# A change to a kernel

A Trainium2 kernel in raw Bass. Each change is traced through the code before it is run; then its result is given, and at the end why.

## The inputs

From the reference program:

~~~python
D_MODEL = 2048
BATCH = 1
SEQ = 256
DEPTH = 1
MEM_LEN = 256
CHUNK = 64
EPS = 1e-6
GLA_HEADS = 4
GLA_DK = D_MODEL // 16
GLA_DV = D_MODEL // 8
GLA_QK = GLA_HEADS * GLA_DK
GLA_V = GLA_HEADS * GLA_DV
GLA_RANK = 16
GLA_TAU = 16.0
GDN_HEADS = 8
GDN_DK = D_MODEL // 16
GDN_DV = D_MODEL // 16
GDN_QK = GDN_HEADS * GDN_DK
GDN_V = GDN_HEADS * GDN_DV
CONV_W = 4
XA_HEADS = 4
XA_DH = D_MODEL // 8
XA_W = XA_HEADS * XA_DH
N_BRANCH = 3
D_FF = ((8 * D_MODEL // 3 + 255) // 256) * 256
IN_SIZES = (GLA_QK, GLA_QK, GLA_V, GLA_RANK, GLA_V,
            2 * GDN_QK + GDN_V, GDN_HEADS, GDN_HEADS, GDN_V,
            XA_W, N_BRANCH * D_MODEL)
W_IN_COLS = sum(IN_SIZES)
kernel_name = "hybrid_gla_gdn_memxattn_macaron"
_drawn_inputs = setup_inputs
def setup_inputs(seed: int = 0) -> dict:
    key = jax.random.key(seed)
    ks = iter(list(jax.random.split(key, 40)))
    L = DEPTH
    def dense(shape, fan_in):
        return jax.random.normal(next(ks), shape, jnp.float32) * (fan_in ** -0.5)
    def gain(n):
        return 1.0 + 0.02 * jax.random.normal(next(ks), (L, n), jnp.float32)
    x = jax.random.normal(next(ks), (BATCH, SEQ, D_MODEL), jnp.float32)
    mem = jax.random.normal(next(ks), (BATCH, MEM_LEN, D_MODEL), jnp.float32)
    dt = jnp.exp(jax.random.uniform(next(ks), (L, GDN_HEADS), jnp.float32,
                                    jnp.log(1e-3), jnp.log(1e-1)))
    gdn_dt_bias = dt + jnp.log(-jnp.expm1(-dt))
    gdn_a_log = jnp.log(jax.random.uniform(next(ks), (L, GDN_HEADS), jnp.float32, 1.0, 16.0))
    return {
        "x": x,
        "mem": mem,
        "n_ffn1_pre": gain(D_MODEL),
        "w_ffn1_gu": dense((L, D_MODEL, 2 * D_FF), D_MODEL),
        "w_ffn1_down": dense((L, D_FF, D_MODEL), D_FF),
        "n_ffn1_post": gain(D_MODEL),
        "n_mix_pre": gain(D_MODEL),
        "w_in": dense((L, D_MODEL, W_IN_COLS), D_MODEL),
        "gla_w_lr2": dense((L, GLA_RANK, GLA_QK), GLA_RANK),
        "gla_b_lr": 0.1 * jax.random.normal(next(ks), (L, GLA_QK), jnp.float32),
        "gla_norm": gain(GLA_DV),
        "gdn_conv": dense((L, CONV_W, 2 * GDN_QK + GDN_V), CONV_W),
        "gdn_a_log": gdn_a_log,
        "gdn_dt_bias": gdn_dt_bias,
        "gdn_norm": gain(GDN_DV),
        "mem_norm": gain(D_MODEL),
        "w_mem_kv": dense((L, D_MODEL, 2 * XA_W), D_MODEL),
        "w_up_gla": dense((L, GLA_V, D_MODEL), GLA_V),
        "w_up_gdn": dense((L, GDN_V, D_MODEL), GDN_V),
        "w_up_xa": dense((L, XA_W, D_MODEL), XA_W),
        "w_out": dense((L, D_MODEL, D_MODEL), D_MODEL),
        "n_mix_post": gain(D_MODEL),
        "n_ffn2_pre": gain(D_MODEL),
        "w_ffn2_gu": dense((L, D_MODEL, 2 * D_FF), D_MODEL),
        "w_ffn2_down": dense((L, D_FF, D_MODEL), D_FF),
        "n_ffn2_post": gain(D_MODEL),
    }
def setup_inputs(seed=0):
    import zlib
    import numpy as np
    out = dict(_drawn_inputs(seed))
    spreads = {}
    factors = {'n_ffn1_pre': 2.868,
     'n_ffn1_post': 4.085,
     'gla_norm': 132.684,
     'gdn_norm': 132.445,
     'mem_norm': 29.717,
     'n_mix_post': 3.944,
     'n_ffn2_pre': 18.825,
     'n_ffn2_post': 93.76,
     'gla_b_lr': 2.807}
    for name, (base, spread) in spreads.items():
        noise = np.random.default_rng([zlib.crc32(name.encode()), seed]).standard_normal(out[name].shape)
        drawn = base * np.exp(spread * noise) if base else spread * noise
        out[name] = __import__('jax').numpy.asarray(drawn.astype(out[name].dtype))
    for name, factor in factors.items():
        out[name] = (out[name] * factor).astype(out[name].dtype)
    return out
~~~

## The kernel

This version passes the check below. Parts that the changes do not touch are left out, as marked.

~~~python
import math
import concourse.bass as bass
from concourse import mybir
from contextlib import ExitStack
D = 2048
SEQ = 256
P = 128
NT = SEQ // P
D_FF = ((8 * D // 3 + 255) // 256) * 256
CW = 512
UK = 2
RING = 4
RAW = 2 * RING
LOOK = RING
EPS = 1e-6
GLA_H, GLA_DK, GLA_DV = 4, D // 16, D // 8
GLA_TAU = 16.0
GDN_H, GDN_D = 8, D // 16
XA_H, XA_D = 4, D // 8
GLA_QK, GLA_V, RANK = GLA_H * GLA_DK, GLA_H * GLA_DV, 16
GDN_W = GDN_H * GDN_D
XA_W = XA_H * XA_D
TAPS = 4
NEG = -1e30
IN_GQ = 0
IN_GK = IN_GQ + GLA_QK
IN_GV = IN_GK + GLA_QK
IN_LR = IN_GV + GLA_V
IN_GR = IN_LR + RANK
IN_DQ = IN_GR + GLA_V
IN_DK = IN_DQ + GDN_W
IN_DV = IN_DK + GDN_W
IN_B = IN_DV + GDN_W
IN_A = IN_B + GDN_H
IN_DZ = IN_A + GDN_H
IN_XQ = IN_DZ + GDN_W
IN_GATE = IN_XQ + XA_W
KT_D = D // P
KT_F = D_FF // P
KT_O = GLA_V // P
U_D, U_F, U_O = KT_D // UK, KT_F // UK, KT_O // UK
N_GU = D_FF // CW
NG = 4
PHASES = [("gu1", N_GU * 2 * U_D), ("down1", 4 * U_F), ("mem", 4 * U_D), ("proj", NG * 4 * U_D),
          ("gates0", 6 * U_D), ("up0", 6 * U_O), ("gates1", 6 * U_D), ("up1", 6 * U_O),
          ("out", 4 * U_D), ("gu2", N_GU * 2 * U_D), ("down2", 4 * U_F)]
CHUNKS = {"gu1": 2 * N_GU, "down1": 4, "mem": 4, "proj": 4 * NG, "gates0": 6, "up0": 6, "gates1": 6,
          "up1": 6, "out": 4, "gu2": 2 * N_GU, "down2": 4}
UB, QB = {}, {}
_u = _q = 0
for _name, _n in PHASES:
    UB[_name], QB[_name] = _u, _q
    _u += _n
# ... lines 54 to 60 stand in the diff
SUBST = 28
STEP_AT = ([0, 1, None, 2, 3, SPLIT_SUMS, 4, 5, None] + list(range(6, 14)) + [SUBST] + list(range(14, 26)) + 32 * [None])
BLOCK = 16
OUT_UNIT, IN_UNIT = 16, 18
LEVELS = (4, 5, 6)
TAKE_AT = [U_D - 1, 2 * U_D - 1, STEP_AT.index(22) + 2, 4 * U_D - 1, 5 * U_D - 1, 6 * U_D - 1]
T_X, T_U, T_M3, T_H2 = 0, 4, 8, 9
R_X, R_MEM, R_D1, R_H1, R_OUT, R_H2, R_D2 = range(7)
LOADED = 48
NORMS = [(R_X, None), (R_MEM, None), (R_D1, None), (R_H1, None), (R_OUT, 0), (R_OUT, 1), (R_H2, None), (R_D2, 0), (R_D2, 1)]
SKEW = RING
QUADS = U_D
TURN_AT, UPPER_AT, LOWER_AT = 4, 11, 12
SEVEN_AT = (2, 4, 6)
N7 = len(SEVEN_AT)
DOWN_AT = (4, 7, 10, 13, 16, 19)
D7 = len(DOWN_AT)
SIDES_AHEAD = 3
SPLIT_SMALL = 20
ONCE = {"act_once": ("wsm_hi", "small_T_ready", "small_out", "tanh_b", "lrT_ready", "softplus", "exp_g", "exp_rest"),
        "pe_once": ("small_done", "small_rows", "lrT_done", "gsum_done"),
        "dve_once": ("wsm_lo", "beta", "a_bias", "softplus_sum", "logdecay", "g_hi", "g_lo", "g_out", "g_rest", "neg_beta", "eye")}
ACT_GROUP = ("qexp_ready", "dec_ready", "xq_ready", "sq_ready", "sq_hi", "rn_log", "rn_ready", "xa_exp",
             "kb_ready", "probT_ready", "xa_hi", "gqk_ready", "lsl_ready", "bias_c", "gxe_ready", "wT_ready", "attx_ready",
             "state_ready", "gsq_ready", "osq_ready", "gln", "oln", "grn_ready", "orn_ready")
LOG_SCALE = -0.5 * math.log(GDN_D)
def hybrid_layer(nc, a, out, h_dram, mk_dram, mv_dram):
    fp32 = mybir.dt.float32
    f32r = mybir.dt.float32r
    u32 = mybir.dt.uint32
    ALU = mybir.AluOpType
    ACT = mybir.ActivationFunctionType
    AXX = mybir.AxisListType.X
    ds = bass.ds
    with ExitStack() as ctx:
        def sb(name, shape, dt=fp32):
            return ctx.enter_context(nc.sbuf_tensor(name, shape, dt))
        def overlay(*groups):
            made = {}
            most, size = 0, {fp32: 4, f32r: 4, mybir.dt.bfloat16: 2}
            for group in groups:
                total = 0
                with ExitStack() as c:
                    for name, shape, dt in group:
                        made[name] = c.enter_context(nc.sbuf_tensor(name, shape, dt))
                        n = size[dt]
                        for s in shape[1:]:
                            n *= s
                        total += -(-n // 32) * 32
                most = max(most, total)
            sb("held_" + groups[0][0][0], [P, most // 4])
            return made
        sems = {}
        def sem(name):
            if name not in sems:
                sems[name] = ctx.enter_context(nc.semaphore(name))
            return sems[name]
        def once(name):
            for of, names in ONCE.items():
                if name in names:
                    return sem(of), names.index(name) + 1
        def in_group(name, g=0):
            if name in ACT_GROUP:
                return sem("act_group"), g * len(ACT_GROUP) + (ACT_GROUP.index(name) + 1)
            return sem(name), g + 1
        whi = sb("whi", [P, RING, UK, CW], f32r)
        ov = overlay([("raw", [P, RAW, UK, CW], fp32)], [("wlo", [P, RAW, UK, CW], f32r)])
        raw, wlo = ov["raw"], ov["wlo"]
        ov = overlay(
            [("act_hi", [P, KT_F, SEQ], f32r), ("act_lo", [P, KT_F, SEQ], f32r)],
            [("u_hi", [P, KT_D, SEQ], f32r), ("u_lo", [P, KT_D, SEQ], f32r),
             ("o_hi", [P, 3, KT_O, SEQ], f32r), ("o_lo", [P, 3, KT_O, SEQ], f32r),
             ("msum", [P, NT, CW], fp32), ("mtmp", [P, NT, CW], fp32)],
            [("below", [P, 2 * KT_D, SEQ], fp32), ("mkn", [P, NT, CW], fp32), ("mvn", [P, NT, CW], fp32),
             ("mkT", [P, 4, SEQ], fp32), ("wsm", [P, KT_D, 32], fp32), ("wsm2", [P, KT_D, 64], f32r),
             ("small_T", [64, SEQ], fp32)],
            [("below_post", [P, 80, SEQ], fp32), ("post_a", [P, 2, CW], fp32)],
            [("res_mix", [P, NT, D], fp32), ("post_mix", [P, D], fp32)],
            [("vec", [4 * KT_D + 4, P], fp32), ("convn", [TAPS * 24, P], fp32)],
            [("below_sh", [P, KT_F - 4, SEQ], fp32), ("side_hi", [P, 8, P], f32r),
             ("below_sl", [P, KT_F - 4, SEQ], fp32), ("side_lo", [P, 8, P], f32r)])
        side_hi, side_lo = ov["side_hi"], ov["side_lo"]
# ... lines 143 to 183 left out
        nat, res, pr, yr, gates = (ov[k] for k in ("nat", "res", "pr", "yr", "gates"))
# ... lines 185 to 257 left out
        def side_tile(s, m):
            n = 3 * s + m
            return (side_hi[:, n, :], side_lo[:, n, :]) if n < 8 else (last_side[0][:, :], last_side[1][:, :])
        def side_parts():
            two = lambda v: v[:, 0:6, :].rearrange("p (s m) n -> p s m n", m=3)
            return ((two(side_hi), two(side_lo), side[:, 0:2, 0:3, :]),
                    (side_hi[:, 6:8, :], side_lo[:, 6:8, :], side[:, 2, 0:2, :]),
# ... lines 265 to 310 left out
            return sem("rows_swapped"), 256 * (r + 1)
# ... lines 312 to 496 left out
                pl.wait_ge(sem("rows_turned"), r + 1)
# ... lines 498 to 604 left out
        def _(pe):
# ... lines 606 to 651 left out
                                                        (lo, whi[:, (j0 + j) % RING]))):
                                ins = nc.tensor.matmul(acc[:, par, t, :], x[:, UK * j + k, t * P:(t + 1) * P],
                                                       w[:, k, :], start=False,
                                                       stop=j == count - 1 and k == UK - 1 and m == 2)
                        if t == 1:
                            ins.then_inc(unit_used, 1)
                            if after is not None:
                                after(j - (count - SKEW))
                    if t == 0:
                        ins.then_inc(sem("first_half"), 1)
            def transposed(tq, src, pair, free=0):
                if not isinstance(tq, int) or tq - free > 0:
                    pe.wait_ge(t_lo, half_tiles(tq - free))
                v = mix[:, 2 * pair:2 * pair + 2, :].rearrange("p b (k s) -> p (b k) s", s=SEQ)
                for blk in range(4):
                    for t in range(NT):
                        ins = nc.tensor.transpose(v[:, blk, t * P:(t + 1) * P], src[:, t, blk * P:(blk + 1) * P], ident)
                ins.then_inc(t_done, 1)
            def gu(f, i, first):
                base, q = UB[f"gu{f + 1}"], QB[f"gu{f + 1}"] // 2
                def between(j):
                    if first and j < U_D - 1:
                        pe.wait_ge(t_lo, half_tiles((T_X, T_H2)[f]) + j + 2)
                    if first and f == 0 and j == U_D:
                        pe.wait_ge(sem("vecs_in"), 5 * 16)
                        nc.tensor.transpose(mix[:, 3, 0:4 * KT_D + 4], vec[:, :], ident[0:4 * KT_D + 4, 0:4 * KT_D + 4])
                        nc.tensor.transpose(mix[:, 3, P:P + TAPS * 24], convn[:, :],
                                            ident[0:TAPS * 24, 0:TAPS * 24]).then_inc(sem("vecT_done"), 1)
                if first:
                    front(f, q)
                    pe.wait_ge(t_lo, half_tiles((T_X, T_H2)[f]) + SKEW + 1)
                for half in range(2):
                    chunk(at(base, i, 2 * U_D, half * U_D), half * U_D, U_D, x_hi, x_lo, half, q + i, between,
                          skip=SKEW if first and half == 0 else 0)
            def products(bank, sides, weights, start, stop):
                for m, (a, b) in enumerate(((0, 0), (0, 1), (1, 0))):
                    ins = nc.tensor.matmul(bank, sides[a], weights[b], start=start and m == 0, stop=stop and m == 2)
                return ins
            def pair_stage(f, i, count, n_of, x_hi, x_lo, seven_at, side_of):
                qa = QB[f"gu{f + 1}"] // 2
                freed = {(0, 0): (sem("gate_row"), rows_at(f, i, 0)), (0, 1): (acc_out[0], qa + i),
                         (1, 0): (sem("up_row"), rows_at(f, i, 0)), (1, 1): (acc_out[1], qa + i)}
                def eight(q):
                    for c in range(2):
                        j = 2 * q + c
                        pe.wait_ge(lo_ready, n_of(j) + 1)
                        if q == U_F - 2 and c == 0:
                            pe.wait_ge(sem("act_lo"), (f + 1) * N_GU + 1)
                        for t in range(NT):
                            if q == 0:
                                pe.wait_ge(*freed[c, t])
                            for k in range(UK):
                                rows, cols = UK * q + k, slice(t * P, (t + 1) * P)
                                ins = products(acc[:, c, t, :], (x_hi[:, rows, cols], x_lo[:, rows, cols]),
                                               (whi[:, j % RING, k, :], wlo[:, j % RAW, k, :]),
                                               q == 0 and k == 0, q == count - 1 and k == UK - 1)
                            if q == count - 1 and t == 0:
                                ins.then_inc(sem("row_done"), 1)
                        ins.then_inc(unit_used, 1)
                def seven(q, s):
                    g, u = 2 * q, 2 * q + 1
                    first, last = s == 0, s == len(seven_at) - 1
                    x = lambda k, cols: (x_hi[:, UK * q + k, cols], x_lo[:, UK * q + k, cols])
                    w = lambda j, k: (whi[:, j % RING, k, :], wlo[:, j % RAW, k, :])
                    total = lambda m: (wsum_hi[:, m, :], wsum_lo[:, m, :])
                    pe.wait_ge(lo_ready, n_of(g) + 1)
                    products(mix[:, 0, :], x(0, TOP), w(g, 0), first, last)
                    products(acc[:, 0, 0, :], x(1, TOP), w(g, 1), False, False).then_inc(unit_used, 1)
                    pe.wait_ge(lo_ready, n_of(u) + 1)
                    products(mix[:, 3, :], side_of(s, 1), w(u, 0), first, last)
                    products(acc[:, 1, 0, :], side_of(s, 2), w(u, 1), False, False).then_inc(unit_used, 1)
                    pe.wait_ge(sem("sum_lo"), sevens(f, i, s, 1, 1))
                    products(mix[:, 1, :], side_of(s, 3), total(0), first, last)
                    products(mix[:, 2, :], side_of(s, 0), total(1), first, last)
                    products(acc[:, 0, 1, :], x(1, BOTTOM), total(2), False, False).then_inc(sem("sum_used"), 1)
                for q in range(count):
                    if q in seven_at:
                        seven(q, seven_at.index(q))
                    else:
                        eight(q)
# ... lines 732 to 741 stand in the diff
            def down_pairs(f):
                base = UB[f"down{f + 1}"]
                def side_of(s, m):
                    if m == 1:
                        pe.wait_ge(sem("down_lo"), f * D7 + s + 1)
                    return down_hi[:, s, m, :], down_lo[:, s, m, :]
                pe.wait_ge(sem("act_lo"), (f + 1) * N_GU)
                pair_stage(f, N_GU, U_F, lambda j: base + j, act_hi, act_lo, DOWN_AT, side_of)
            def first_rows(f, c):
                if f == 0:
                    pe.wait_ge(sem(f"x_in{c}"), 16)
                else:
                    pe.wait_ge(sem("h_first"), c + 1)
                v = mix[:, 2 * c:2 * c + 2, :].rearrange("p b (k s) -> p (b k) s", s=SEQ)
                for blk in range(4):
                    ins = nc.tensor.transpose(v[:, blk, 0:P], nat[:, 0, c * CW + blk * P:c * CW + (blk + 1) * P], ident)
                ins.then_inc(sem("first_done"), 1)
            def second_rows(f, c):
                if f == 0:
                    pe.wait_ge(sem(f"x_in{4 + c}"), 16)
                else:
                    pe.wait_ge(sem("h_ready"), 4 + c + 1)
                v = mix[:, 2 * c:2 * c + 2, :].rearrange("p b (k s) -> p (b k) s", s=SEQ)
                for blk in range(4):
                    ins = nc.tensor.transpose(v[:, blk, P:2 * P], nat[:, 1, c * CW + blk * P:c * CW + (blk + 1) * P], ident)
                ins.then_inc(t_done, 1)
            def norm_chunk(f, c):
                if f == 0:
                    pe.wait_ge(sem(f"x_in{c}"), 16)
                else:
                    pe.wait_ge(sem("h_ready"), 4 + c + 1)
                transposed((T_X, T_H2)[f] + c, nat[:, :, c * CW:(c + 1) * CW], c % 2, min(c, 1))
            def down(f):
                base, q = UB[f"down{f + 1}"], QB[f"down{f + 1}"] // 2
                down_pairs(f)
                for i in (1,):
                    for half in range(2):
                        last = (f, i, half) == (1, 1, 1)
                        chunk(at(base, i, 2 * U_F, half * U_F), (2 * i + half) * U_F, U_F, act_hi, act_lo, half, q + i,
                              skew=SKEW if last else 0)
                        if last:
                            back(at(base, i, 2 * U_F, half * U_F), (2 * i + half) * U_F, U_F, act_hi, act_lo, half)
            def memory():
                base, q = UB["mem"], QB["mem"] // 2
                def between(j):
                    j += 2 * U_D * i
                    if j in (3, 5, 7, 9):
                        c = (j - 3) // 2
                        pe.wait_ge(sem("h_ready"), c + 1)
                        transposed(T_U + c, nat[:, :, c * CW:(c + 1) * CW], c % 2, min(c, 1))
                pe.wait_ge(sem("rows_lo"), R_MEMORY + 4)
                for i in range(2):
                    for half in range(2):
                        chunk(at(base, i, 2 * U_D, half * U_D), half * U_D, U_D, x_hi, x_lo, half, q + i, between)
            def small_steps(j):
                if j == 0:
                    pe.wait_ge(*once("wsm_lo"))
                    for k in range(KT_D):
                        for m, x in enumerate((u_hi, u_lo)):
                            ins = nc.tensor.matmul(mix[0:64, 0, 0:SEQ], wsm2[:, k, :], x[:, k, :],
                                                   start=k == 0 and m == 0, stop=k == KT_D - 1 and m == 1)
                    ins.then_inc(once("small_done")[0], 1)
                if j == 1:
                    pe.wait_ge(*once("small_T_ready"))
                    for t in range(NT):
                        ins = nc.tensor.matmul(mix[:, 1, t * 32:(t + 1) * 32], small_T[:, t * P:(t + 1) * P], fold[:, :],
                                               start=True, stop=True)
                    ins.then_inc(once("small_rows")[0], 1)
                if j == 3:
                    pe.wait_ge(*once("small_out"))
                    for t in range(NT):
                        ins = nc.tensor.transpose(mix[0:RANK, 1, t * P:(t + 1) * P], small[:, t, 0:RANK], ident)
                    ins.then_inc(once("lrT_done")[0], 1)
                if j == 7:
                    pe.wait_ge(*once("logdecay"))
                    av = st[:, 0].rearrange("p t h -> p (t h)")
                    nc.tensor.matmul(mix[:, 2, 0:16], tri[:, :], av, start=True, stop=True)
                    nc.tensor.matmul(mix[:, 2, 16:32], ones[:, :], av, start=True, stop=True).then_inc(once("gsum_done")[0], 1)
            def mixer_steps(slot, g):
                j = STEP_AT[slot]
# ... lines 822 to 1024 left out
        def _(ac):
# ... lines 1026 to 1158 left out
            def down(f):
                n0, q = UB[f"down{f + 1}"], QB[f"down{f + 1}"] // 2
                def tasks(j):
                    if j == 8 and i == 0:
                        upper_act((f + 1) * N_GU - 1, act_hi[:, KT_F - 4:KT_F, :])
                    if f == 0 and j + 2 * U_F * i in MEM_AT:
                        c = MEM_AT.index(j + 2 * U_F * i)
                        ac.wait_ge(sem(f"res_in{c % 2}"), 16 * (c // 2 + 1))
                        squares(R_MEM, c, res[:, c % 2])
                    if f == 0 and j + 2 * U_F * i - MEM_TIME in MEM_AT:
                        c = MEM_AT.index(j + 2 * U_F * i - MEM_TIME)
# ... lines 1170 to 1471 left out
        def _(ve):
# ... lines 1473 to 1536 left out
            def gu(f, i, first):
                n0, q = UB[f"gu{f + 1}"], QB[f"gu{f + 1}"] // 2
                k = (R_X, R_H2)[f]
                def tasks(j):
# ... lines 1541 to 1548 left out
                    if j == 15:
# ... lines 1550 to 1554 left out
                        ins.then_inc(sem("side_lo"), 1)
# ... lines 1556 to 1726 left out
            def down(f):
                n0, q = UB[f"down{f + 1}"], QB[f"down{f + 1}"] // 2
                def tasks(j):
# ... lines 1730 to 1735 left out
                    if f == 0 and j + 2 * U_F * i in MEM_AT:
                        c = MEM_AT.index(j + 2 * U_F * i)
                        ve.wait_ge(sem(f"res_in{c % 2}"), 16 * (c // 2 + 1))
                        turn_rows(turned, res[:, c % 2], sem("rows_turned"))
                    if f == 0 and j + 2 * U_F * i - MEM_TIME in MEM_AT:
                        c = MEM_AT.index(j + 2 * U_F * i - MEM_TIME)
# ... lines 1742 to 1744 left out
                    if f == 0 and j + 2 * U_F * i == MEM_AT[3] + 1:
# ... lines 1746 to 2034 left out
                turn_rows(m_turned, msum, sem("rows_turned"))
# ... lines 2036 to 2048 left out
                                ve.wait_ge(sem("rows_turned"), R_MIXED + n)
# ... lines 2050 to 2142 left out
~~~

## The check

Each version is built for the chip and then run in the instruction-level simulator with its race detector on. The run must end, and the outputs must be finite and agree with the reference within bounds. A version can fail by a data race, a semaphore race, a deadlock, NaN or inf, wrong values, a read of memory that it has not written, or a refusal by the build. The simulator fills memory that was never written with NaN and refuses most reads of bytes that still belong to an earlier tile.

## Change 1, to the kernel above

~~~diff
--- before.py
+++ after.py
@@ -54,7 +54,7 @@
     _q += CHUNKS[_name]
 N_UNITS = _u
 SPLIT_SUMS = 27
-MEM_AT, MEM_TIME = (46, 56, 66, 76), 9
+MEM_AT, MEM_TIME = (45, 54, 63, 72), 9
 M_TIME = 7
 R_MEMORY, R_MIXED = 0, 4
 OUT_AT, LAST_OUT_AT = 11, 42
@@ -732,10 +732,11 @@
             def quads(f, i):
                 base = UB[f"gu{f + 1}"]
                 def side_of(s, m):
+                    if s == 0 and m == 1:
+                        pe.wait_ge(sem("side_lo"), f + 1)
                     if m == 3:
                         return tuple(v[:, UK * SEVEN_AT[s], BOTTOM] for v in (x_hi, x_lo))
                     return side_tile(s, m)
-                pe.wait_ge(sem("side_lo"), f + 1)
                 if f == 0:
                     pe.wait_ge(sem("vecT_ready"), 3)
                 pair_stage(f, i, QUADS, lambda j: at(base, i, 2 * U_D, j), x_hi, x_lo, SEVEN_AT, side_of)
~~~

### Trace

1. The diff, in order.
 - `MEM_AT` goes from (46, 56, 66, 76) to (45, 54, 63, 72), with `MEM_TIME` still 9. It sets the slots in `down(0)` where ScalarE and VectorE handle memory chunks c = 0..3. Touched: `res[:, c % 2]`, `turned`, `res_in0/1`, `rows_turned` and `rows_swapped`.
 - In `quads`, the PE wait on `side_lo` >= f + 1 moves from before `pair_stage` into `side_of`, under s == 0 and m == 1. Touched: `side_hi`, `side_lo`, `last_side`.

2. Slot range. D_FF = 5632, so KT_F = 44, U_F = 22 and 2·U_F = 44. The slot number is j + 44·i. Starts become i = 1, j = 1, 10, 19, 28; finishes (start + 9) become 54, 63, 72, 81, which are j = 10, 19, 28, 37. The task at `MEM_AT[3] + 1` becomes slot 73. All are below 88. Is any chunk dropped? No, every slot exists within i = 1.

3. The moved PE wait. `seven(2, 0)` issues products on `mix[:, 0, :]` and `acc[:, 0, 0, :]` from x and w alone, then evaluates `side_of(s, 1)`. That argument is computed before its matmul is emitted, so the wait precedes it. `side_of(s, 2)`, then 3, then 0 follow. Tiles 0 and 2 are therefore read after the wait, and s = 1, 2 follow on the same queue. No side tile is read ahead of the wait.

4. Did the old wait also protect a bank or a weight slot? The q = 0 and q = 1 trips are `eight`; they wait on `lo_ready` per unit and, at q = 0, on `freed[c, t]` for all four acc halves. Bank `mix[:, 3]`, which held the vector transposes, is still preceded by `vecT_ready` >= 3 for f = 0. VectorE increments `side_lo` at its j == 15 task in `gu`, so the count does not depend on these PE units if that task lies in the first column block; its guard is partly unprinted. The `mix[:, 0]` product now precedes the `side_lo` wait, but it still follows a `lo_ready` wait for a later unit of the VectorE stream. This hunk shows no fault.

5. Order of the memory tasks, old timing. VectorE: slot 46 turns chunk 0, 55 finishes 0, 56 turns 1, 65 finishes 1, 66 turns 2, 75 finishes 2, 76 turns 3, 85 finishes 3. Each finish comes one slot before the next start.

6. New timing. Slot 45 turns 0. At slot 54 both tests hold: 54 is `MEM_AT[1]`, and 54 − 9 = 45 is `MEM_AT[0]`. In program order the first `if` is the start: `ve.wait_ge(sem("res_in1"), 16)`, then `turn_rows(turned, res[:, 1], sem("rows_turned"))`. Only then comes the block with c = 0, the finish. Slots 63 and 72 repeat this with (2, 1) and (3, 2); slot 81 finishes 3 alone.

7. Does `turned` have a slot per chunk? The call passes plain `turned` each time, while `res` is indexed by c % 2, so the same buffer is rewritten. Its reader is the swap gated by `pl.wait_ge(sem("rows_turned"), r + 1)`, whose completion is counted as `rows_swapped` at `256 * (r + 1)`, that is 16 DMAs of 16 per r. Those transfers run asynchronously to VectorE. The Trainium skill's DMA page says that only the full completion count shows the data has landed; issue or queue placement does not.

8. What orders turn 1 after swap 0? The only printed wait before it is on `res_in1`, a load of a different buffer. The swap's completion is the natural wait of the finish block (its body, 1742-1744, is unprinted), and it now follows the overwrite. Nine slots of `lo_ready` work give time, not an order. Nothing printed makes weight-unit progress depend on `rows_swapped`.

9. The swap's result side. Once turn 1 raises `rows_turned` to 2, GpSimd may issue swap 1 while VectorE has not finished chunk 0. If its target is also single, DMA writes meet the reads of chunk 0. The 256 threshold could also receive increments from swap 1, a semaphore hazard. Any further GpSimd wait is unprinted; it would remove these but not the overwrite in step 8. Is a cycle possible? VectorE's turn 1 needs only the res load, and finish 0 needs swap 0, already released, so none appears.

10. ScalarE has the same inversion: squares of chunk 1 before its task for chunk 0, using the other `res` half. At slot 63 chunk 2 reads `res[:, 0]` after its second load, whose release is unprinted.

11. Weighing: the `side_lo` hunk closes. The spacing of 9 equal to `MEM_TIME` reverses start and finish, leaving a VectorE write of `turned` unordered with the swap of the preceding chunk. The semaphore hazard ranks second. The forecast is a data race, tempered by the unprinted bodies of `turn_rows` and the finish block.

Verdict before the run: it fails with a data race (chance of passing: 17 in 100).

### Result

The version failed with a data race.

~~~text
RaceCondition: Single-core race (core 0)
WRITE(nat) without proper synchronization with prior op READ(nat) that updates rows_swapped to 16, but this WRITE only waited on rows_swapped >= 0. The prior op is SDMA packets on SWDGE queue 0 (qPoolDynamic) engines 0,1,2,3,4,5,6,7,8,9,10,11,12,13,14,15 (#185 on engine 0).
Prior Instruction I-2180 :  PL DMACopy wait:S[rows_turned]>=1 out=[dt.float32@nat_set+3072:[[4096, 32], [1, 256]]] in=[dt.float32@nat_set+1024:[[4096, 32], [1, 256]]] queue=qPoolDynamic mode=Copy oob_is_err=True cce_op=AluOpType.bypass single_packet=False ant_dge_precooked=False  update:S[rows_swapped]+=16
Current Instruction I-13808 : DVE StreamTranspose wait:S[res_in1]>=16 out=[dt.float32@nat_set+1024:[[4096, 128], [64, 4], [256, 4], [1, 32]]] in=[dt.float32@res_set+1024:[[2048, 128], [1, 512]]] 
~~~

## Trying a fix

Step 8 found it: I-13808 is turn 1, waiting only on `res_in1` >= 16 while rewriting `nat_set+1024`, which swap DMA I-2180 reads towards `rows_swapped`. `MEM_AT`'s spacing of 9 caused it; `MEM_TIME` 8 puts each finish one slot before the next start, on both engines.

~~~diff
--- before.py
+++ after.py
@@ -55,5 +55,5 @@
 N_UNITS = _u
 SPLIT_SUMS = 27
-MEM_AT, MEM_TIME = (45, 54, 63, 72), 9
+MEM_AT, MEM_TIME = (45, 54, 63, 72), 8
 M_TIME = 7
 R_MEMORY, R_MIXED = 0, 4
~~~

Finishes move to slots 53, 62, 71 and 80, so each precedes the starts at 54, 63 and 72, as in the passing version. The finish likely waits for the full `rows_swapped` count, which orders the rewrite of `turned` and the next swap. ScalarE's order is restored too. The remaining risk is an unprinted task tied to a slot, or a buffer not yet free at the earlier slots; the run had already reached turn 1 without complaint. Chance of passing: 85 in 100.

The patched version passed the check.

The pass confirms that finishes at 53, 62 and 71 ahead of the starts at 54, 63 and 72 remove the reported race; the patched version was not run on a chip. It cures the fault and keeps the new `MEM_AT` and the moved `side_lo` wait. It gives up one slot between start and finish, eight in place of nine. That the finish waits for `rows_swapped` remains a reading of left-out lines.

## Why change 1 failed

The deciding rule is on the Trainium skill's page on DMA: only the full completion count shows that a DMA has finished. The message shows that turn 1 had waited for none of it, `rows_swapped >= 0`. Before the change the order of slots protected these lines: chunk 0 finished at 55 and chunk 1 started at 56, likely after the unprinted finish block had waited. On a chip too nothing orders the overwrite after the DMA's read, so data could be corrupted, although nine slots may leave time; not run.

The trace in hindsight. The forecast was right. Step 6 decided it, and steps 7 and 8 carried it to the unordered overwrite. The result settles step 8's doubt that a hidden wait might order turn 1. Step 8's finish wait, step 9's second swap and semaphore hazard, and step 10's ScalarE release rested on left-out lines; step 4 did so in part. The failing run reports nothing of steps 9 or 10. In the patched version the inversion that both engines shared is gone. It keeps the moved `side_lo` wait and passes, which agrees with steps 3 and 4, though no run tested that hunk alone.

To carry over. When the start slots of a software-pipelined task are moved closer, compare the spacing with the start-to-finish delay if the starts reuse one buffer. A smaller spacing puts the next start before the finish, and at equality the order of the blocks in the code decides. A start that comes before the finish no longer has the finish's waits in front of it, so some other wait or an explicit drain must order it after the buffer's last use.
